# A change to a kernel

A Trainium2 kernel in raw Bass. Each change is traced through the code before it is run; then its result is given, and at the end why.

## The inputs

From the reference program:

~~~python
D_MODEL = 1024
BATCH = 1
SEQ = 512
DEPTH = 2
HEAD_DIM = 64
QBLOCK = 128
N_A = 8
N_B = 8
N_B_KV = 2
WINDOW = 128
N_C = 8
N_IDX = 8
D_IDX = 32
TOPK_MAX = 256
N_D = 8
Q_LORA = 256
KV_LORA = 128
QK_NOPE = 64
QK_ROPE = 32
V_DIM = 64
ROPE_THETA = 10000.0
REL_BUCKETS = 32
REL_MAX_EXACT = 16
REL_MAX_DIST = 128
REL_SLOTS = N_B + N_C
D_FF = 4 * D_MODEL
EPS = 1e-6
EVEN_SIZES = (N_A * HEAD_DIM, N_A * HEAD_DIM, N_A * HEAD_DIM, N_A,
              N_B * HEAD_DIM, N_B_KV * HEAD_DIM, N_B_KV * HEAD_DIM)
EVEN_IN = sum(EVEN_SIZES)
EVEN_OUT = N_A * HEAD_DIM + N_B * HEAD_DIM
ODD_SIZES = (N_C * HEAD_DIM, HEAD_DIM, HEAD_DIM,
             N_IDX * D_IDX, D_IDX, N_IDX,
             Q_LORA, KV_LORA, QK_ROPE)
ODD_IN = sum(ODD_SIZES)
ODD_OUT = N_C * HEAD_DIM + N_D * V_DIM
kernel_name = "hybrid_fox_swa_dsa_mla_trunk"
_drawn_inputs = setup_inputs
def setup_inputs(seed: int = 0) -> dict:
    key = jax.random.key(seed)
    ks = jax.random.split(key, 20)
    NE = (DEPTH + 1) // 2
    NO = DEPTH // 2
    f32 = jnp.float32
    def nrm(k, shape, fan_in):
        return jax.random.normal(k, shape, f32) * (fan_in ** -0.5)
    def gain(k, shape):
        return 1.0 + 0.02 * jax.random.normal(k, shape, f32)
    return {
        "x": jax.random.normal(ks[0], (BATCH, SEQ, D_MODEL), f32),
        "norm_mix_e": gain(ks[1], (NE, D_MODEL)),
        "w_in_e": nrm(ks[2], (NE, D_MODEL, EVEN_IN), D_MODEL),
        "b_forget": 2.0 + 0.5 * jax.random.normal(ks[3], (NE, N_A), f32),
        "sink_logits": 0.5 * jax.random.normal(ks[4], (NE, N_B), f32),
        "w_out_e": nrm(ks[5], (NE, EVEN_OUT, D_MODEL), EVEN_OUT),
        "norm_mix_o": gain(ks[6], (NO, D_MODEL)),
        "w_in_o": nrm(ks[7], (NO, D_MODEL, ODD_IN), D_MODEL),
        "norm_cq": gain(ks[8], (NO, Q_LORA)),
        "norm_ckv": gain(ks[9], (NO, KV_LORA)),
        "w_uq": nrm(ks[10], (NO, Q_LORA, N_D * (QK_NOPE + QK_ROPE)), Q_LORA),
        "w_ukv": nrm(ks[11], (NO, KV_LORA, N_D * (QK_NOPE + V_DIM)), KV_LORA),
        "w_out_o": nrm(ks[12], (NO, ODD_OUT, D_MODEL), ODD_OUT),
        "norm_mlp": gain(ks[13], (DEPTH, D_MODEL)),
        "w_mlp1": nrm(ks[14], (DEPTH, D_MODEL, D_FF), D_MODEL),
        "w_mlp2": nrm(ks[15], (DEPTH, D_FF, D_MODEL), D_FF),
        "rel_bias": 0.5 * jax.random.normal(ks[16], (REL_BUCKETS, REL_SLOTS), f32),
        "norm_final": gain(ks[17], (D_MODEL,)),
    }
def setup_inputs(seed=0):
    import zlib
    import numpy as np
    out = dict(_drawn_inputs(seed))
    spreads = {}
    factors = {'norm_mix_e': 4.436,
     'sink_logits': 8.0,
     'norm_mix_o': 5.97,
     'norm_cq': 8.0,
     'norm_ckv': 8.0,
     'norm_final': 2.868}
    for name, (base, spread) in spreads.items():
        noise = np.random.default_rng([zlib.crc32(name.encode()), seed]).standard_normal(out[name].shape)
        drawn = base * np.exp(spread * noise) if base else spread * noise
        out[name] = __import__('jax').numpy.asarray(drawn.astype(out[name].dtype))
    for name, factor in factors.items():
        out[name] = (out[name] * factor).astype(out[name].dtype)
    return out
~~~

## The kernel

This version passes the check below. Parts that the changes do not touch are left out, as marked.

~~~python
from contextlib import ExitStack
import numpy as np
import concourse.bass as bass
from concourse import mybir
F32 = mybir.dt.float32
F32R = mybir.dt.float32r
BF16 = mybir.dt.bfloat16
ALU = mybir.AluOpType
ACT = mybir.ActivationFunctionType
AX = mybir.AxisListType
P = 128
D = 1024
KT = D // P
S = 512
NQ = S // P
# ... lines 16 to 19 left out
TAKEN = -3e38
HD = 64
NH = 8
W = 128
N_IDX, D_IDX = 8, 32
# ... lines 25 to 28 left out
ROPE = 32
# ... lines 30 to 32 left out
C_LEN, B_LEN = S + P - 1, 2 * W + P - 1
# ... lines 34 to 68 left out
SQ_BEFORE = {k: sum(NORM_TILES[1:i]) for i, k in enumerate(NORMS)}
ADD_BEFORE = {k: sum(n - 1 for m, n in zip(NORMS[1:i], NORM_TILES[1:i]) if m != "cq") for i, k in enumerate(NORMS)}
# ... lines 71 to 79 left out
EVEN, ODD = slab_plan()
EVEN_AT = {e[0]: n for n, e in enumerate(EVEN)}
FA = EVEN_AT["fa"]
LEAD = 5
SLABS_AT = {-2: (5,), -1: (6, 7), 0: (8,), 1: (9,), 2: (10, 11), 3: (12,), 4: (13, 14), 5: (15,), 6: (16,), 7: (17,), 9: (18,)}
V_INSIDE = (3, 6, 10, 13)
SPARE_STEP = 12
OUT_TILES_AT = {10: ((0, 0, 1),), 11: ((0, 1, 2),), 12: ((0, 2, 3),), 13: ((0, 3, 4),), 14: ((0, 4, 6),), 15: ((1, 0, 3),)}
LAST_OUT_TILES = ((1, 3, 7), (0, 6, 7), (2, 0, 1))
W_SPARE = 21
SPARE_STEP1 = 28
IDX_TILES = tuple(((3 + (2 + 2 * i) // 8, (2 + 2 * i) % 8), (3 + (3 + 2 * i) // 8, (3 + 2 * i) % 8)) for i in range(N_IDX))
N_IN0 = 0
N_OUT0 = N_IN0 + len(EVEN)
SPLIT0 = len(EVEN) - 1
N_MLP0 = N_OUT0 + KT
N_IN1 = N_MLP0 + 2 * KT * GROUPS
N_OUT1 = N_IN1 + len(ODD)
N_MLP1 = N_OUT1 + KT
N_END = N_MLP1 + 2 * KT * GROUPS
NAR = N_IN1
# ... lines 101 to 103 left out
def trunk(nc, x, norm_mix_e, w_in_e, b_forget, sink_logits, w_out_e, norm_mix_o, w_in_o, norm_cq, norm_ckv,
          w_uq, w_ukv, w_out_o, norm_mlp, w_mlp1, w_mlp2, rel_bias, norm_final,
          c_onehot, c_fixed, c_rope, out):
    with ExitStack() as ctx:
        def sb(name, shape, dt=F32):
# ... lines 109 to 111 left out
        bank = [ctx.enter_context(nc.psum_tensor(f"bank{i}", [P, 512], F32)) for i in range(8)]
# ... lines 113 to 120 left out
        xT = sb("xT", [P, KT, S])
# ... lines 122 to 138 left out
        probs = sb("probs", [P, 2, 1280])
        probT_h = sb("probT_h", [P, 1280], F32R)
        probT_l = sb("probT_l", [P, 1280], F32R)
        score = sb("score", [P, 1152])
# ... lines 143 to 150 left out
        rsum = sb("rsum", [P, 2, 4])
        widx = sb("widx", [P, NQ, N_IDX])
        best8 = sb("best8", [P, 3, 8])
        fin = sb("fin", [P, 4, NQ])
        x_sums = sb("x_sums", [P, NQ])
# ... lines 156 to 165 left out
        def pair_slot():
            return {"q": tiles(2), "q2": tiles(2), "k1": tiles(2), "k2": tiles(2), "v": tiles(NQ, 2 * P)}
        pairs = [pair_slot(), pair_slot()]
        kb = (tiles(2), tiles(2))
        vb = tiles(NQ, 2 * P)
# ... lines 171 to 181 left out
        vd = tiles(NQ, 2 * NH * HD)
# ... lines 183 to 185 left out
        cq = (tiles(2), tiles(2))
        ckv = (take(S), take(S))
        kc = (take(S), take(S))
        vc = tiles(NQ, P)
        w_spare1 = (wuq[0][:, 0, :], wuq[0][:, 1, :])
        qi = (qd[0], qd[1])
        ki = (kd[0][:, 0, :], kd[1][:, 0, :])
        kr = [[kd[a][HD * (1 - e):HD * (2 - e), e, :] for e in range(2)] for a in range(2)]
        rstd_odd = mask_c[:, 0:2 * S].bitcast(F32)
        relu = probs[:, 1, 0:1152]
        SC = {1: (0, 256), 2: (256, 384), 3: (640, 512)}
        praw = probs[:, :, :].rearrange("p a b -> p (a b)")
        uq_raw = praw[:, 0:1536].rearrange("p (k n) -> p k n", k=2)
        ukv_raw = praw[:, 1536:2560]
        tbuf_flat = tbuf[:, :, :].rearrange("p a b -> p (a b)")
        x_tok = [(praw[:, 0:512], praw[:, 512:1024]), (praw[:, 1024:1536], praw[:, 1536:2048]),
                 (tbuf_flat[:, 0:512], tbuf_flat[:, 512:1024]), (score[:, 0:512], score[:, 512:1024])]
        x_rows = (praw[:, 0:1024], praw[:, 1024:2048], tbuf_flat, score[:, 0:1024])
        otok = praw[:, 0:2048].rearrange("p (a n) -> p a n", a=2)
        qc_raw = [rope[:, :], strip_raw[:, 0, :], strip_raw[:, 1, :], rstd[:, :]]
        diag = [sqsum, sq[:, 1, :]]
# ... lines 207 to 210 left out
        w_scaled = rstd_q[0:N_IDX, :]
# ... lines 212 to 216 left out
        x_loaded = [sem(f"x_loaded{a}") for a in range(NQ)]
# ... lines 218 to 229 left out
        slab_taken = sem("slab_taken")
# ... lines 231 to 252 left out
        scores_ready = sem("scores_ready")
# ... lines 254 to 276 left out
        low_lo = sem("low_lo")
        wi_scaled = sem("wi_scaled")
        wi_turned = sem("wi_turned")
        widx_ready = sem("widx_ready")
        idx_ready = sem("idx_ready")
        relu_ready = sem("relu_ready")
        idx_added = sem("idx_added")
# ... lines 284 to 290 left out
        qi_lo = sem("qi_lo")
# ... lines 292 to 324 left out
        def weights_of(n):
            def block(w, col, width=P, row=0, rows=D):
                return w[row:row + rows, col:col + width].rearrange("(k p) n -> p k n", p=P)
            if n < N_OUT0:
                name, col = EVEN[n]
                return block(w_in_e[0], col, NH if name == "fa" else P)
# ... lines 331 to 443 left out
        N_LOW = len(low_pieces())
# ... lines 445 to 448 left out
        def _(sp):
            def load_slab(n, src=None):
# ... lines 451 to 453 left out
                if n == NAR:
                    w = w_in_o[0]
                    dst = raw[:, n % 2, :].rearrange("p (k n) -> p k n", k=KT)
                    for c0, c1, d0 in ((896, 960, 0), (1320, 1352, 64), (1336, 1352, 96), (1320, 1336, 112)):
                        sp.dma_start(dst[:, :, d0:d0 + c1 - c0],
                                     w[:, c0:c1].rearrange("(k p) n -> p k n", p=P)).then_inc(raw_loaded[n % 2], 16)
# ... lines 460 to 482 left out
            def load_strip(j):
# ... lines 484 to 486 left out
                if attention(j) == "B":
                    row, off, width, c0 = j % NH, C_LEN, 2 * W, 2
                else:
                    row, off, width, c0 = NH + j % NH, 0, S, 0
                src = bias_rows[row:row + 1, off:off + width + P - 1]
                src = bass.AP(src.tensor, src.offset, [[1, P], [1, width]])
                sp.dma_start(strip_raw[:, slot, c0:c0 + width], src).then_inc(strip_loaded[slot], 16)
# ... lines 494 to 537 left out
        def _(pe):
            mm = nc.tensor.matmul
            def product(dst, lhs, rhs, start=True, stop=True, check=True):
                mm(dst, lhs[0], rhs[0], start=start, stop=False, skip_group_check=not check)
                mm(dst, lhs[0], rhs[1], start=False, stop=False, skip_group_check=not check)
                return mm(dst, lhs[1], rhs[0], start=False, stop=stop, skip_group_check=not check)
# ... lines 544 to 579 left out
            def spread(norm):
                pe.wait_ge(diag_ready, NORMS.index(norm) + 1)
                mm(bank[0][:, :], ones[:, :], sq[:, 0, :], start=True, stop=True).then_inc(spread_done, 1)
            def turn_values(n, b):
                pe.wait_ge(slab_taken, n + 1)
# ... lines 585 to 588 left out
            def mlp_group(n0, H0, norm, g):
                base = n0 + 16 * g
                for s in range(2 * KT):
                    n = base + s
                    pe.wait_ge(slab_taken, n - 3)
# ... lines 594 to 604 left out
            def scores(j):
# ... lines 606 to 624 left out
                for i, (blk, b, col, width, _) in enumerate(units(j)):
# ... lines 626 to 628 left out
                    qs = slice(P * blk, P * (blk + 1))
                    last_in_bank = i + 1 == len(units(j)) or units(j)[i + 1][1] != b
                    if kind == "B":
# ... lines 632 to 634 left out
                        c0 = 0 if width == 258 else 128
# ... lines 636 to 648 left out
                    else:
# ... lines 650 to 659 left out
                        else:
# ... lines 661 to 664 left out
                            if blk:
                                c0, w = SC[blk]
# ... lines 667 to 678 left out
            def turn_probs(j, parts_of=lambda kind: range(4)):
                slot = j % 2
                if j == 0:
                    pe.wait_ge(slab_taken, 3)
                if j == 2 * NH:
                    pe.wait_ge(slab_taken, N_OUT1)
# ... lines 685 to 690 left out
                for i in parts_of(attention(j)):
                    kt, b, col, q0, nq = parts[i]
# ... lines 693 to 745 left out
            def latent_query(h):
                if h == 0:
                    pe.wait_ge(p_lo, SPLIT0 + 4)
                    pe.wait_ge(low_lo, N_LOW)
                else:
                    pe.wait_ge(dq_taken, h)
                if h == 2:
                    pe.wait_ge(slab_taken, N_IN1 + 8)
                if h >= 3 and h % 2:
                    pe.wait_ge(dk_taken, (h + 1) // 2)
                for k in range(2):
                    last = product(query_bank(h)[:, :],
# ... lines 758 to 760 left out
            def latent_keys(t):
# ... lines 762 to 765 left out
                product(key_bank(t)[:, :], (wuk[0][:, P * t:P * (t + 1)], wuk[1][:, P * t:P * (t + 1)]),
# ... lines 767 to 779 left out
            def first_slab(n, norm_part=None, after=KT - 1):
                if n >= 4:
                    pe.wait_ge(slab_taken, n - 1 if n >= 6 else n - 3)
                if n >= 6 and is_v(n - 2):
                    pe.wait_ge(p_lo, placed(n - 2))
                rows = HD if n == FA else P
                slab(n, n % 2, pj(n)[0:rows, :], (xh, xl), (lambda k: pe.wait_ge(xg_lo, k + 1)) if n == 0 else None,
                     width=rows, norm_part=norm_part, after=after)
            def turn_own(n):
                pe.wait_ge(slab_taken, n + 1)
                for a in range(NQ):
                    last = nc.tensor.transpose(pj(n)[:, P * a:P * (a + 1)], tbuf[:, n % 2, P * a:P * (a + 1)], ident[:, :])
                last.then_inc(vt_ready, 1)
            def first_out_tiles(i, k0, k1):
                if i < 2:
                    pe.wait_ge(slab_taken, N_OUT0 - 1 + i)
# ... lines 796 to 829 left out
            def out_projection(n0, last):
# ... lines 831 to 838 left out
                for n in range(n0 + 2, n0 + KT):
                    if n >= n0 + 4:
                        pe.wait_ge(slab_taken, n - 3)
# ... lines 842 to 844 left out
            for a in range(NQ):
# ... lines 846 to 855 left out
            def bias_products():
                pe.wait_ge(setup_loaded, 16 * N_SETUP)
                for c in range(2):
                    last = mm(bank[1 + c][0:2 * NH, :], table, onehot[:, 512 * c:512 * (c + 1)], start=True, stop=True)
# ... lines 860 to 872 left out
            for n in range(N_OUT0 + 3, N_OUT0 + KT):
                if n >= N_OUT0 + 4:
                    pe.wait_ge(slab_taken, n - 3)
# ... lines 876 to 879 left out
            def input_slab(i, hooks={}):
                n = N_IN1 + i
                pe.wait_ge(slab_taken, n - 3)
                slab(n, n % 2, pj(n)[:, :], (xh, xl), (lambda k: pe.wait_ge(xg_lo, 2 * KT + k + 1)) if i == 0 else None,
                     hooks=hooks)
            input_slab(0, {4: lambda: sum_squares("mix_o")})
            input_slab(1, {3: lambda: spread("mix_o")})
            input_slab(2)
            pe.wait_ge(slab_taken, N_IN1)
            slab_tiles(N_IN1 + 3, range(2), range(KT))
            pe.wait_ge(wi_scaled, 1)
            for a in range(NQ):
                last = nc.tensor.transpose(bank[3][:, 8 * a:8 * a + 8], w_scaled[:, P * a:P * (a + 1)],
                                           ident[0:8, 0:8])
            last.then_inc(wi_turned, 1)
            for i in range(N_IDX):
                r = 32 * (i % 4)
                if i == 0:
                    pe.wait_ge(ki_lo, 1)
                if i == 1:
                    pe.wait_ge(ki_spread, 1)
                if i % 4 == 0:
                    pe.wait_ge(qi_lo, i // 4 + 1)
                for blk in (1, 2, 3):
                    if i:
                        pe.wait_ge(relu_ready, 3 * (i - 1) + blk)
                    w = SC[blk][1]
                    qs = slice(P * blk, P * (blk + 1))
                    product(bank[blk - 1][:, 0:w], (qi[0][r:r + 32, i // 4, qs], qi[1][r:r + 32, i // 4, qs]),
                            (ki[0][r:r + 32, 0:w], ki[1][r:r + 32, 0:w])).then_inc(idx_ready, 1)
                for m, k in IDX_TILES[i]:
                    if k == 0:
                        pe.wait_ge(slab_taken, N_IN1 + m - 3)
                    slab_tiles(N_IN1 + m, [k], range(KT))
            slab_tiles(N_IN1 + 5, range(2, KT), range(KT))
            def latent_values(a):
                if a == 0:
                    pe.wait_ge(p_lo, SPLIT0 + 3)
                    pe.wait_ge(low_lo, N_LOW)
                if a >= 2:
                    pe.wait_ge(dv_lo, a - 1)
                ts = slice(P * a, P * (a + 1))
                product(bank[1 + a % 2][:, :], (ckv[0][:, ts], ckv[1][:, ts]), wuv).then_inc(dv_ready, 1)
            pe.wait_ge(relu_ready, 3 * N_IDX)
            def cq_read():
                pe.wait_ge(norm_ready, NORMS.index("cq") + 1)
                sum_squares("ckv")
            def first_latents():
                heads(2 * NH, 4 * NH, steps1[:1])
            input_slab(6, {2: lambda: sum_squares("cq")})
            input_slab(7, {1: lambda: spread("cq"), 6: cq_read})
            pe.wait_ge(widx_ready, 1)
            turn_values(N_IN1 + 6, 3)
# ... lines 933 to 942 left out
            pe.wait_ge(slab_taken, N_END)
            sum_squares("final")
            pe.wait_ge(xg_hi, XG_BEFORE["final"] + KT)
            for a in range(NQ):
                for half in range(2):
# ... lines 948 to 950 left out
                    for k in range(4):
                        last = nc.tensor.transpose(bank[1 + i % 6][:, P * k:P * (k + 1)],
                                                   xT[:, 4 * half + k, P * a:P * (a + 1)], ident[:, :])
                    last.then_inc(fin_turned, 1)
        @block.scalar
        def _(act):
            def copy(dst, src, scale=1.0):
                return nc.scalar.activation(dst, src, ACT.Copy, scale=scale)
# ... lines 959 to 967 left out
            def split_slab(n):
                if n < N_END:
                    split(n % 2, raw_count(n), n - 1 if n >= 2 else None)
# ... lines 971 to 990 left out
            def normed_hi(norm, m):
                copy(normed(norm)[0][:, m, :], xT[:, m, :], gain[:, GAIN[norm] + m:GAIN[norm] + m + 1]).then_inc(xg_hi, 1)
            def projected(p, name, n, parts=range(2)):
                t = tbuf[:, n % 2, :]
                if name[0] == "v":
# ... lines 996 to 1000 left out
                    b = pj(n)[:, :].rearrange("p (a e c) -> p a e c", a=NQ, e=2)
                    copy(v_halves(v_tile(name))[0], b).then_inc(p_hi, 1)
                    return
                act.wait_ge(slab_taken, n + 1)
                if name[0:2] in ("ka", "qa"):
# ... lines 1006 to 1013 left out
                    else:
                        for e in parts:
                            rows = slice(HD * e, HD * (e + 1))
                            copy(own["q"][rows, e, :], t[rows, :])
                            last = copy(own["q2"][HD:P, e, :], t[rows, :])
                    if 1 in parts:
                        last.then_inc(p_hi, 1)
                elif name[0:2] == "qb":
# ... lines 1022 to 1024 left out
                    for e in parts:
                        rows = slice(HD * e, HD * (e + 1))
                        last = copy(qb[i % 2][rows, e, :], t[rows, :])
# ... lines 1028 to 1035 left out
                elif name == "nar":
                    copy(ki[0][0:32, :], t[0:32, :]).then_inc(p_hi, 1)
                    copy(w_scaled, t[32:32 + N_IDX, :], float(N_IDX ** -0.5)).then_inc(wi_scaled, 1)
                    for r in range(32, P, 32):
                        copy(ki[0][r:r + 32, :], t[0:32, :])
                elif name == "kv":
# ... lines 1042 to 1044 left out
                    b = bank[3][:, :].rearrange("p (a c) -> p a c", a=NQ)
# ... lines 1046 to 1052 left out
                else:
                    i = int(name[2])
                    copy(qi[0][:, i, :], t).then_inc(p_hi, 1)
# ... lines 1056 to 1064 left out
            def mlp_group(n0, H0, g, norm=None, low=False):
                for s in range(2 * KT):
# ... lines 1067 to 1072 left out
                    elif norm:
                        m = s - KT
                        square(norm, m, xT[:, m, :], (slab_taken, n + 1))
                        if norm == "final":
                            copy(xT[:, m, :], xT[:, m, :], gain[:, GAIN[norm] + m:GAIN[norm] + m + 1]).then_inc(xg_hi, 1)
# ... lines 1078 to 1100 left out
            def probs_hi(s, parts=range(3)):
                for k, (b, c0, w) in enumerate(pt_banks(s)):
# ... lines 1103 to 1107 left out
                    copy(probT_h[:, 512 * k:512 * k + w], bank[b][:, c0:c0 + w]).then_inc(pt_hi, 1)
# ... lines 1109 to 1138 left out
            def late_query(i):
                act.wait_ge(slab_taken, N_OUT1)
                copy(xh[0:HD, i, :], qc_raw[i][0:HD, :])
                copy(xl[HD:P, i, :], qc_raw[i][HD:P, :]).then_inc(late_hi, 1)
            def latent_key_hi(h):
# ... lines 1144 to 1147 left out
                rows = slice(HD * e, HD * (e + 1))
                copy(kd[0][rows, e, :], tbuf[rows, 1, :]).then_inc(dk_hi, 1)
# ... lines 1150 to 1153 left out
            def first_step(s):
# ... lines 1155 to 1168 left out
                for n in slabs_of(s):
                    split_slab(n + 2)
# ... lines 1171 to 1196 left out
            def out_projection(n0, norm):
                for m in range(KT):
                    n = n0 + m
                    act.wait_ge(slab_done, n + 1)
                    if m > 2:
                        split_slab(n + 2)
                    elif m == 1:
                        split_slab(n0 + 3)
                        split(n0 % 2, raw_count(n0 + 4), n0 + 1)
                    square(norm, m, xT[:, m, :], (slab_taken, n + 1))
# ... lines 1207 to 1212 left out
            for key, src in (("mix_e", norm_mix_e[0]), ("mlp0", norm_mlp[0]), ("mix_o", norm_mix_o[0]),
                             ("mlp1", norm_mlp[1]), ("final", norm_final), ("cq", norm_cq[0]), ("ckv", norm_ckv[0])):
                rows = src.shape[0] // P
                act.dma_start(g_rows[GAIN[key]:GAIN[key] + rows, :], src.rearrange("(t p) -> t p", p=P))\
# ... lines 1217 to 1223 left out
            split_slab(0)
# ... lines 1225 to 1229 left out
            for m in range(KT):
                if m in (0, 4):
                    act.wait_ge(x_copied_v, 2 * NQ - 1 + m // 4)
# ... lines 1233 to 1238 left out
            split_slab(2)
# ... lines 1240 to 1245 left out
            split_slab(3)
# ... lines 1247 to 1249 left out
            split_slab(4)
# ... lines 1251 to 1253 left out
            split_slab(5)
# ... lines 1255 to 1259 left out
            split_slab(6)
# ... lines 1261 to 1269 left out
            split_slab(N_IN1 + 2)
            projected(p0, "nar", N_IN1)
            split_slab(N_IN1 + 3)
            projected(p0 + 1, "qi0", N_IN1 + 1)
            act.wait_ge(ki_lo, 1)
            for r in range(32, P, 32):
                last = copy(ki[1][r:r + 32, :], f32(ki[1][0:32, :]))
            last.then_inc(ki_spread, 1)
            projected(p0 + 2, "qi1", N_IN1 + 2)
            for i in range(N_IDX):
                for blk in (1, 2, 3):
                    c0, w = SC[blk]
                    act.wait_ge(idx_ready, 3 * i + blk)
                    if i:
                        act.wait_ge(idx_added, 3 * (i - 1) + blk)
                    else:
                        act.wait_ge(low_lo, N_LOW)
                    nc.scalar.activation(relu[:, c0:c0 + w], bank[blk - 1][:, 0:w], ACT.Relu,
                                         scale=float(D_IDX ** -0.5)).then_inc(relu_ready, 1)
                if i in (1, 5):
                    split_slab(N_IN1 + 4 + i // 4)
                if i == 4:
                    projected(p0 + 3, "cq0", N_IN1 + 3)
            split_slab(N_IN1 + 6)
            projected(p0 + 4, "cq1", N_IN1 + 4)
            act.wait_ge(kr_rotated, 2)
            copy(kr[0][1], kr64)
            copy(kr[0][0], kr64).then_inc(kr_hi, 1)
            act.wait_ge(kr_lo, 1)
            copy(kr[1][0], f32(kr[1][1])).then_inc(kr_ready, 1)
            def latent_values_hi(a):
                act.wait_ge(diag_ready, NORMS.index("ckv") + 1)
# ... lines 1302 to 1306 left out
            split_slab(N_IN1 + 7)
            root("cq")
            split_slab(N_IN1 + 8)
# ... lines 1310 to 1315 left out
            split_slab(N_IN1 + 9)
            heads(2 * NH, 4 * NH, steps[:1])
            split_slab(N_IN1 + 10)
# ... lines 1319 to 1323 left out
            split_slab(N_OUT1)
# ... lines 1325 to 1327 left out
            split_slab(N_OUT1 + 1)
# ... lines 1329 to 1335 left out
            for a in range(NQ):
# ... lines 1337 to 1341 left out
        def _(pool):
# ... lines 1343 to 1355 left out
            def low(m):
                for i, (src, dst) in enumerate(low_pieces()[m::KT]):
                    pool.wait_ge(low_hi, low_before(m) + i + 1)
                    sub(dst[1], src, dst[0].bitcast(F32)).then_inc(low_lo, 1)
            def prepare(j):
                slot, h = j % 2, j % NH
                if attention(j) == "A":
# ... lines 1363 to 1366 left out
                    nc.gpsimd.tensor_scalar(pairs[(h // 2) % 2]["q2"][0:64, h % 2, :], rstd_q[0:64, :], gate[:, 2 + h:3 + h],
                                            gate[:, 2 + NH + h:3 + NH + h], ALU.mult, ALU.add).then_inc(prep_ready, 1)
# ... lines 1369 to 1400 left out
            def diagonal(j):
# ... lines 1402 to 1404 left out
                nc.gpsimd.tensor_tensor(diag[j % 2].rearrange("p (a c) -> p a c", a=NQ),
                                        ident.unsqueeze(1).to_broadcast([P, NQ, P]),
                                        rsum[:, j % 2, :].unsqueeze(2).to_broadcast([P, NQ, P]),
                                        ALU.mult).then_inc(diag_made, 1)
# ... lines 1409 to 1419 left out
            def split_key(h):
# ... lines 1421 to 1426 left out
                rows = slice(HD * e, HD * (e + 1))
                sub(kd[1][rows, e, :], tbuf[rows, 1, :], kd[0][rows, e, :].bitcast(F32)).then_inc(dk_lo, 1)
# ... lines 1429 to 1434 left out
            def cut_future():
                pool.wait_ge(score_clear, 1)
                for blk in (1, 2, 3):
                    c0 = SC[blk][0] + P * blk
                    last = nc.gpsimd.affine_select(out=score[:, c0:c0 + P], in_=score[:, c0:c0 + P], compare_op=ALU.is_ge,
                                                   fill=NEG, base=0, pattern=[[-1, P]], channel_multiplier=1)
                last.then_inc(causal_cut, 1)
            def split_key_index():
                pool.wait_ge(p_hi, SPLIT0 + 1)
                sub(ki[1][0:32, :], tbuf[0:32, N_IN1 % 2, :], ki[0][0:32, :].bitcast(F32)).then_inc(ki_lo, 1)
            def split_query_index(i):
                pool.wait_ge(p_hi, SPLIT0 + i + 2)
                sub(qi[1][:, i, :], tbuf[:, (N_IN1 + i + 1) % 2, :], qi[0][:, i, :].bitcast(F32)).then_inc(qi_lo, 1)
# ... lines 1448 to 1497 left out
        def _(dve):
# ... lines 1499 to 1504 left out
            def mean_squares(norm, sums):
                width = {"cq": Q_LORA, "ckv": KV_LORA}.get(norm, D)
                dve.wait_ge(sum_ready, NORMS.index(norm) + 1)
                own.link(v.tensor_scalar(fin[:, 0, :], sums, 1.0 / width, EPS, ALU.mult, ALU.add))
                v.reciprocal(fin[:, 1, :], fin[:, 0, :]).then_inc(rec_ready, 1)
            def refined_root(norm):
                ms, b, y = fin[:, 0, :], fin[:, 1, :], fin[:, 2, :]
                dve.wait_ge(root_ready, NORMS.index(norm) + 1)
                own.link(v.scalar_tensor_tensor(b, y, -0.5, y, ALU.mult, ALU.mult))
                own.link(v.tensor_tensor(b, b, ms, ALU.mult))
                own.link(v.scalar_tensor_tensor(fin[:, 3, :], b, 1.5, y, ALU.add, ALU.mult))
            def token_factors(norm):
                mean_squares(norm, bank[0][:, 0:NQ])
                refined_root(norm)
            def diagonal(norm):
                for a in range(NQ):
                    last = v.tensor_scalar(sq[:, 0, P * a:P * (a + 1)], ident, fin[:, 3, a:a + 1], None, ALU.mult)
# ... lines 1522 to 1525 left out
            def take_factors(norm, dst, factor=None):
# ... lines 1527 to 1529 left out
                else:
                    last = v.tensor_tensor(dst, bank[0][:, :], factor, ALU.mult)
# ... lines 1532 to 1536 left out
            def take_slab(n, scale=1.0, dst=None):
                dve.wait_ge(slab_done, n + 1)
                if n in (N_IN1 + 2, N_IN1 + 3, N_IN1 + 4) and dst is None:
# ... lines 1540 to 1543 left out
                    else:
                        dve.wait_ge(qi_lo, n - N_IN1 - 2)
# ... lines 1546 to 1549 left out
                v.scalar_tensor_tensor(tbuf[:, n % 2, :] if dst is None else dst, pj(n)[:, :], scale, rstd[:, :], ALU.mult, ALU.mult)\
                    .then_inc(slab_taken, 1)
            def add_squares(norm, m):
# ... lines 1553 to 1555 left out
                v.tensor_tensor(sqsum[:, :], sqsum[:, :], sq[:, m % 2, :], ALU.add).then_inc(sq_added, 1)
            def normed_lo(norm, m):
# ... lines 1558 to 1560 left out
                v.scalar_tensor_tensor(lo, xT[:, m, :], gain[:, GAIN[norm] + m:GAIN[norm] + m + 1],
                                       f(hi), ALU.mult, ALU.subtract).then_inc(xg_lo, 1)
            def projected(p, name, n):
                t = tbuf[:, n % 2, :]
                if name == "fa":
                    dve.wait_ge(gate_hi, 1)
                    own.link(sub(rstd_q[32:64, :], rstd_q[32:64, :], pairs[0]["k2"][32:64, 0, :]))
                    for own_pair in pairs:
                        for e in range(2):
                            last = v.tensor_scalar(own_pair["k2"][0:64, e, :], rstd_q[0:64, :], gate[:, 0:1], gate[:, 1:2],
                                                   ALU.mult, ALU.add)
# ... lines 1572 to 1574 left out
                if name[0] == "v":
                    hi, lo = v_halves(v_tile(name))
                    last = sub(lo, pj(n)[:, :].rearrange("p (a e c) -> p a e c", a=NQ, e=2), hi)
                elif name[0:2] == "ka":
                    own_pair = pairs[int(name[2]) % 2]
                    for e in range(2):
                        rows = slice(HD * e, HD * (e + 1))
                        last = sub(own_pair["k2"][HD:P, e, :], t[rows, :], own_pair["k1"][rows, e, :])
                elif name[0:2] in ("qa", "qb"):
                    i = int(name[2])
                    to = pairs[i % 2]["q"] if name[1] == "a" else qb[i % 2]
                    for e in range(2):
                        rows, other = slice(HD * e, HD * (e + 1)), slice(HD * (1 - e), HD * (2 - e))
                        last = sub(to[other, e, :], t[rows, :], to[rows, e, :])
                elif name == "kb":
                    for kv in range(2):
                        rows = slice(HD * kv, HD * (kv + 1))
                        for d in range(2):
                            last = sub(kb[1][HD * d:HD * (d + 1), kv, :], t[rows, :], kb[0][rows, kv, :])
                elif name == "kv":
                    b = bank[3][:, :].rearrange("p (a c) -> p a c", a=NQ)
                    last = sub(vc[:, :, HD:P], b[:, :, HD:P], vc[:, :, 0:HD])
                elif name[0:2] == "cq" or name == "ckv":
# ... lines 1598 to 1601 left out
                    last = v.scalar_tensor_tensor(lo, t, gain[:, g:g + 1], f(hi), ALU.mult, ALU.subtract)
                last.then_inc(p_lo, 1)
            t0, t1 = probs[0:64, 1, 0:512], probs[0:64, 1, 512:1024]
            s0, s1, q0 = sq[0:64, 0, :], sq[0:64, 1, :], rstd_q[0:64, :]
            def gate_taken():
                dve.wait_ge(slab_done, FA + 1)
                dve.wait_ge(setup_loaded, 16 * N_SETUP)
                own.link(v.tensor_tensor(t0, pj(FA)[0:64, :], rstd[0:64, :], ALU.mult))
                v.tensor_scalar(t0, t0, bfor[0:64, :], None, ALU.add).then_inc(slab_taken, 1)
                dve.wait_ge(slab_taken, FA + 1)
                v.scalar_tensor_tensor(s0, t0, -1.0, t0, ALU.mult, ALU.min).then_inc(fg_in, 1)
            def gate_after_exp():
                dve.wait_ge(fg_out, 1)
                own.link(v.tensor_scalar(s0, s1, 1.0, None, ALU.add))
                own.link(v.scalar_tensor_tensor(t1, s0, -1.0, s1, ALU.add, ALU.subtract))
                v.tensor_scalar(q0, s0, -0.5, 1.5, ALU.mult, ALU.add).then_inc(fg_in, 1)
            def gate_after_log():
# ... lines 1619 to 1621 left out
                own.link(v.tensor_tensor(t1, t1, q0, ALU.mult))
                own.link(v.tensor_tensor(s1, s1, t1, ALU.subtract))
                own.link(v.scalar_tensor_tensor(t0, t0, 0.0, s1, ALU.min, ALU.subtract))
                v.tensor_tensor_scan(q0, s0, t0, 0.0, ALU.mult, ALU.add).then_inc(fg_in, 1)
                dve.wait_ge(fg_in, 3)
            def mlp_group(n0, H0, g, norm=None):
                for s in range(2 * KT):
# ... lines 1629 to 1631 left out
                    if s < KT:
                        H = 8 * g + (H0 + s)
                        t, h = tbuf[:, s % 2, :], sq[:, s % 2, :]
                        v.tensor_tensor(t, ps, rstd[:, :], ALU.mult).then_inc(slab_taken, 1)
                        dve.wait_ge(slab_taken, n + 1)
                        if s >= 2:
                            dve.wait_ge(h_lo, H - 1)
                        v.scalar_tensor_tensor(h, t, 0.0, t, ALU.max, ALU.mult).then_inc(h32, 1)
                        dve.wait_ge(h_hi, H + 1)
                        sub(hid[1][:, s, :], h, hid[0][:, s, :]).then_inc(h_lo, 1)
                    else:
                        m = s - KT
                        v.tensor_tensor(xT[:, m, :], ps, xT[:, m, :], ALU.add).then_inc(slab_taken, 1)
# ... lines 1645 to 1654 left out
            def out_projection(n0, norm):
                for m in range(KT):
                    dve.wait_ge(slab_done, n0 + m + 1)
                    v.tensor_tensor(xT[:, m, :], pj(n0 + m)[:, :], xT[:, m, :], ALU.add).then_inc(slab_taken, 1)
                    if m:
                        add_squares(norm, m)
                    normed_lo(norm, m)
            def maxima(j):
                if j >= 2:
                    dve.wait_ge(exp_done, 3 * (j - 1))
                us = units(j)
                for i, (blk, b, col, w, _) in enumerate(us):
                    dve.wait_ge(scores_ready, 3 * j + b + 1)
                    m = v.reduce_max(negmax[:, j % 2, blk:blk + 1], bank[b][:, col:col + w], AX.X, negate=True)
                    if i + 1 == len(us) or us[i + 1][1] != b:
                        m.then_inc(max_ready, 1)
            def sums(j):
                dve.wait_ge(exp_done, 3 * (j + 1))
                if j >= 2 * NH + 2:
                    dve.wait_ge(diag_made, j - 2 * NH - 1)
                elif j >= 2:
                    dve.wait_ge(probs_ready, 4 * (j - 1))
                v.reciprocal(rsum[:, j % 2, :], expsum[:, j % 2, :]).then_inc(rsum_ready, 1)
            def normalise(j):
                sums(j)
                dve.wait_ge(rsum_ready, j + 1)
                for blk, _, _, w, pc in units(j):
                    pr = probs[:, j % 2, pc:pc + w]
                    v.tensor_scalar(pr, pr, rsum[:, j % 2, blk:blk + 1], None, ALU.mult).then_inc(probs_ready, 1)
            def probs_lo(s, parts=range(3)):
                for k, (b, c0, w) in enumerate(pt_banks(s)):
# ... lines 1686 to 1688 left out
                    c = slice(512 * k, 512 * k + w)
                    sub(probT_l[:, c], bank[b][:, c0:c0 + w], probT_h[:, c]).then_inc(pt_lo, 1)
            def outputs_summed(s):
# ... lines 1692 to 1694 left out
                v.tensor_tensor(o, out_bank(s)[HD:P, :], o, ALU.add).then_inc(o_sum, 1)
# ... lines 1696 to 1723 left out
            def heads(first, last, steps):
                for s in steps:
# ... lines 1726 to 1739 left out
                    if s - FIRST_ROUND_STEP == ROUNDS - EARLY_ROUNDS - 1:
                        v.tensor_scalar(mask_c[:, :], score[:, :], 0.5 * TAKEN, NEG, ALU.is_gt, ALU.mult)\
                            .then_inc(mask_ready, 1)
            def take_latent_query(h):
                scale = float((HD + ROPE) ** -0.5)
# ... lines 1745 to 1750 left out
                v.scalar_tensor_tensor(tbuf[:, 0, :], query_bank(h)[:, :], scale, factor, ALU.mult, ALU.mult)\
                    .then_inc(dq_taken, 1)
            def take_latent_keys(t):
# ... lines 1754 to 1758 left out
                v.tensor_tensor(tbuf[:, 1, :], key_bank(t)[:, :], rstd_k[:, :], ALU.mult).then_inc(dk_taken, 1)
            def top8():
                for blk in (1, 2, 3):
                    c0, w = SC[blk]
                    last = v.max(best8[:, blk - 1, :], score[:, c0:c0 + w])
                own.link(last)
                for blk in (1, 2, 3):
                    c0, w = SC[blk]
                    last = v.match_replace(score[:, c0:c0 + w], best8[:, blk - 1, :], score[:, c0:c0 + w], TAKEN)
                own.link(last)
            def rotate(t):
                a, b = sq[64:96, 0, :], sq[64:96, 1, :]
                v.tensor_tensor(a, t[64:96, :], rope[64:96, :], ALU.mult)
                own.link(v.tensor_tensor(b, t[96:128, :], rope[96:128, :], ALU.mult))
                for r in (0, ROPE):
                    v.tensor_tensor(kr64[r:r + ROPE, :], a, b, ALU.add).then_inc(kr_rotated, 1)
# ... lines 1775 to 1777 left out
            for half, a in ((0, 0), (1, 0), (0, 1), (1, 1), (0, 2), (1, 2), (0, 3), (1, 3)):
                dve.wait_ge(x_turned, 2 * a + half + 1)
                v.tensor_copy(xT[:, 4 * half:4 * half + 4, P * a:P * (a + 1)],
                              bank[2 * a + half][:, :].rearrange("p (k c) -> p k c", k=4)).then_inc(x_copied_v, 1)
            dve.wait_ge(x_copied_v, 2 * NQ)
# ... lines 1783 to 1810 left out
            p0 = SPLIT0
            v.memset(score[:, :], 0.0).then_inc(score_clear, 1)
            rsqrt("mix_o", rstd[:, :])
            take_slab(N_IN1)
            dve.wait_ge(slab_taken, N_IN1 + 1)
            rotate(tbuf[:, N_IN1 % 2, :])
            take_slab(N_IN1 + 1)
            take_slab(N_IN1 + 2)
            dve.wait_ge(wi_turned, 1)
            v.tensor_copy(widx[:, :, :].rearrange("p a b -> p (a b)"), bank[3][:, 0:NQ * N_IDX]).then_inc(widx_ready, 1)
            dve.wait_ge(widx_ready, 1)
            dve.wait_ge(low_lo, N_LOW)
            dve.wait_ge(causal_cut, 1)
            for i in range(N_IDX):
                if i == 4:
                    take_slab(N_IN1 + 3)
                if i == 6:
                    projected(p0 + 3, "cq0", N_IN1 + 3)
                for blk in (1, 2, 3):
                    c0, w = SC[blk]
                    dve.wait_ge(relu_ready, 3 * i + blk)
                    if i:
                        dve.wait_ge(idx_added, 3 * (i - 1) + blk)
                    v.scalar_tensor_tensor(score[:, c0:c0 + w], relu[:, c0:c0 + w], widx[:, blk, i:i + 1],
                                           score[:, c0:c0 + w], ALU.mult, ALU.add).then_inc(idx_added, 1)
            dve.wait_ge(idx_added, 3 * N_IDX)
            def latent_values_lo(a):
                dve.wait_ge(dv_hi, a + 1)
                hi, lo = v_halves(vd)
                v.scalar_tensor_tensor(lo[:, a], bank[1 + a % 2][:, :].rearrange("p (h c) -> p h c", h=NH), fin[:, 3, a:a + 1],
                                       f(hi[:, a]), ALU.mult, ALU.subtract).then_inc(dv_lo, 1)
            steps = head_steps(2 * NH, 4 * NH)
            take_slab(N_IN1 + 4)
            top8()
            projected(p0 + 4, "cq1", N_IN1 + 4)
# ... lines 1846 to 1878 left out
            for a in range(NQ):
# ... lines 1880 to 1882 left out
                v.tensor_scalar(otok[:, a % 2, 0:512], bank[1 + (2 * a) % 6][:, :], fin[:, 3, a:a + 1], None, ALU.mult)\
# ... lines 1884 to 1900 left out
~~~

## The check

Each version is built for the chip and then run in the instruction-level simulator with its race detector on. The run must end, and the outputs must be finite and agree with the reference within bounds. A version can fail by a data race, a semaphore race, a deadlock, NaN or inf, wrong values, a read of memory that it has not written, or a refusal by the build. The simulator fills memory that was never written with NaN and refuses most reads of bytes that still belong to an earlier tile. The race detector takes semaphore waits and drains, with what follows from them, as order. Queue order serves between TensorE's matmuls and transposes, except in the row-tile case below; on another engine it does not order a compute instruction's write after an earlier compute instruction's read, whatever the distance. It also counts as data races, when nothing orders them, two engines on one PSUM bank and 32-partition quadrant, reads included; two matmuls from different row tiles of one tiling mode into one bank and quadrant; and two Pool instructions in which different Q7 cores both read or both write the same 16 partitions, the cores being counted from each operand's start partition. A wait on an engine's compute instruction covers its earlier compute instructions. Most reads of SBUF or PSUM bytes last written under another tensor's name are refused, padding included.

## Change 1, to the kernel above

~~~diff
--- before.py
+++ after.py
@@ -1665,6 +1665,7 @@
                 us = units(j)
                 for i, (blk, b, col, w, _) in enumerate(us):
                     dve.wait_ge(scores_ready, 3 * j + b + 1)
+                    v.tensor_tensor_reduce(bank[b][:, col:col + w], bank[b][:, col:col + w], xT[:, 0, 0:w], -1.0, 3e38, ALU.add, ALU.min, rsum[:, j % 2, blk:blk + 1])
                     m = v.reduce_max(negmax[:, j % 2, blk:blk + 1], bank[b][:, col:col + w], AX.X, negate=True)
                     if i + 1 == len(us) or us[i + 1][1] != b:
                         m.then_inc(max_ready, 1)
~~~

### Trace

1. The diff has one hunk, in `maxima(j)` on the Vector engine. It adds, per unit, `v.tensor_tensor_reduce(bank[b][:, col:col + w], bank[b][:, col:col + w], xT[:, 0, 0:w], -1.0, 3e38, ALU.add, ALU.min, rsum[:, j % 2, blk:blk + 1])`. It touches PSUM bank b (read and write), `xT` tile 0 (read) and `rsum` slot j % 2, column blk (write). No semaphore is added or removed.

2. Operand legality. Output and first input are F32 in PSUM, so the output meets the 4-byte write rule of the Trainium skill's PSUM page. The second input is `xT`, declared `[P, KT, S]` in SBUF, so only one tensor input comes from PSUM. `w` stays within one 512-column bank, so `xT[:, 0, 0:w]` is inside S = 512. `rsum` is `[P, 2, 4]`, and blk runs over 0..3, so its column exists. All operands start at partition 0, so no quadrant differs. Nothing printed gives the build a ground to refuse. The argument order reads as destination, two inputs, scale, initial value, two ops, accumulator output; the Trainium skill does not say whether the builder takes it that way.

3. Is the PE product into the bank ordered before the new write? The line above is `dve.wait_ge(scores_ready, 3 * j + b + 1)`. For j = 0, b = 0 it waits for 1, for b = 2 it waits for 3. For j = 9, b = 1 it waits for 29. The old `reduce_max` read the bank after the same wait, and every unit of a bank is covered, since the wait goes by bank. The write after the matmul is ordered.

4. Is ScalarE kept off the bank meanwhile? The exponent reads the bank after `max_ready`, which is raised by the last `reduce_max` in the bank. The new instruction for each unit stands before that `reduce_max` on the queue, and a wait on an engine's compute instruction covers its earlier compute instructions. That closes for the ScalarE side.

5. Is the new write ordered before the next Vector instruction? For j = 0 and the first unit, the sequence is:
   - `dve.wait_ge(scores_ready, 1)`
   - `tensor_tensor_reduce` writes `bank[b][:, col:col + w]`, with no `then_inc` and no `own.link`
   - `v.reduce_max(negmax[:, 0, blk:blk + 1], bank[b][:, col:col + w], ...)` reads exactly those bytes.
   
   No wait, semaphore or drain stands between the last two. The same holds for a middle trip and the last j, since the loop body has no other wait. The Trainium skill's VectorE page states that the per-op DRAIN does not make a same-engine read-after-write safe. The kernel follows this elsewhere: `own.link(v.tensor_scalar(s0, s1, 1.0, None, ALU.add))` precedes the instruction that reads `s0`, and `dve.wait_ge(rsum_ready, j + 1)` stands between the reciprocal and its reader. The new pair has nothing of the kind, so the detector has an unordered write and read of one PSUM range.

6. The accumulator target. `rsum[:, j % 2, blk:blk + 1]` is later fully overwritten by `v.reciprocal(rsum[:, j % 2, :], expsum[:, j % 2, :])` in `sums(j)`. Before that, is the previous content's last read finished? Before the added write `maxima(j)` waits for `dve.wait_ge(exp_done, 3 * (j - 1))`, which for j = 2 is 3, that is the exponents of head 0, and then for `scores_ready`. The read of `rsum` slot 0 by `normalise(0)` is guarded by `probs_ready` in `sums`, and by `diag_made` for the Pool reader, neither of which `maxima` waits for. The order of steps in `first_step` and `heads` is left out, so whether other waits cover it cannot be settled; it is a second possible race on `rsum`.

7. `xT` tile 0. It is written by Vector or ScalarE in the residual adds and in the final gain, and attention sits between those. The Vector writes of `xT` at the start are followed by `dve.wait_ge(x_copied_v, 2 * NQ)`. No fault is seen here.

8. Values. If the instruction ran in perfect order, the bank would hold -(score + xT), not the score. `reduce_max` and the exponent would then work from altered logits, and the result would be finite but wrong. The output write is therefore not a harmless side effect. That fault is met at the final comparison, after any race report.

9. Weighing. The unordered bank write and `reduce_max` read of step 5 occurs on every schedule at the very first unit of head 0, ahead of the `rsum` question and ahead of the wrong values of step 8. The forecast is a data race on the PSUM bank between the added instruction and the reduction after it.

Verdict before the run: it fails with a data race (chance of passing: 2 in 100).

### Result

The version failed with a data race.

~~~text
RaceCondition: Single-core race (core 0)
READ(bank0) without proper synchronization with prior op WRITE(bank0) which is DVE instruction #57, but this READ is only synchronized with DVE instructions through #54.
Prior Instruction I-8108 : DVE TENSOR_TENSOR_REDUCE_ADD_MIN wait:S[scores_ready]>=1 out=[dt.float32@bank0_set:[[512, 128], [1, 128]], dt.float32@rsum_set:[[8, 128], [1, 1]]] in=[dt.float32@bank0_set:[[512, 128], [1, 128]], dt.float32@xT_set:[[4096, 128], [1, 128]], 300000000000000000000000000000000000000, -1] isa_opcode=174 verify=True op_name=TENSOR_TENSOR_REDUCE_ADD_MIN rd1_en=True subdim=0 shape=CustomDveShape.TTSS imm2=0.0 row=1 perf_max=0 stateful=False 
Current Instruction I-8109 : DVE TensorReduce out=[dt.float32@negmax_set:[[8, 128], [1, 1]]] in=[dt.float32@bank0_set:[[512, 128], [1, 128]]] op=AluOpType.max axis=AxisListType.X negate=True 
~~~

## Why change 1 failed

Another version passed the same check. Against the failing version (the hunks that bear on the fault; 6 others are left out):

~~~diff
--- before.py
+++ after.py
@@ -1665,7 +1669,6 @@
                 us = units(j)
                 for i, (blk, b, col, w, _) in enumerate(us):
                     dve.wait_ge(scores_ready, 3 * j + b + 1)
-                    v.tensor_tensor_reduce(bank[b][:, col:col + w], bank[b][:, col:col + w], xT[:, 0, 0:w], -1.0, 3e38, ALU.add, ALU.min, rsum[:, j % 2, blk:blk + 1])
                     m = v.reduce_max(negmax[:, j % 2, blk:blk + 1], bank[b][:, col:col + w], AX.X, negate=True)
                     if i + 1 == len(us) or us[i + 1][1] != b:
                         m.then_inc(max_ready, 1)
~~~

The added `tensor_tensor_reduce` writes `bank[b][:, col:col + w]`. The next Vector instruction, `v.reduce_max(... bank[b][:, col:col + w] ...)`, reads the same bytes. The only wait in the loop, `dve.wait_ge(scores_ready, 3 * j + b + 1)`, stands before both and orders neither against the other. The new instruction has no `then_inc` and no `own.link`. The message names the pair: I-8108, which waited for `scores_ready` >= 1, wrote 128 columns of bank0. I-8109 read them while synchronized with DVE only through #54, and the write is #57.

The message reports the missing synchronization, and the rule is on the Trainium skill's VectorE page: the DRAIN after a Vector op does not make a same-engine read-after-write safe; here a semaphore wait or an explicit drain was needed between the two.

The repair deletes the `tensor_tensor_reduce` line. That cures the fault, since `reduce_max` again reads only matmul output guarded by `scores_ready`. The other 6 hunks of that diff are not printed; they are given as not bearing on the fault.

A chip would be at risk too. The page measured stale reads between adjacent Vector ops, though not on this PSUM pair. Even in perfect order the bank would hold logits altered by `xT` (not run).

The trace in hindsight. The forecast was right, and step 5 decided it with the exact pair. The counts recompute: 3 * 0 + 0 + 1 = 1, 3 * 0 + 2 + 1 = 3, 3 * 9 + 1 + 1 = 29, and 3 * (2 - 1) = 3.
The result settles step 2's doubt: the build accepted the call, and the message lists `rsum_set` as second output.
Step 4's exponent wait on `max_ready` and step 7's placing of attention rest partly on left-out lines. Step 8's "-(score + xT)" guesses how -1.0 enters; that the logits are overwritten does not depend on it. Step 6's `rsum` doubt stays open (not run). The passing version has neither fault, since the added line is gone.

To carry over. When an instruction is inserted directly before a reader on the Vector engine, check whether it writes what that reader takes. If it does, look for a semaphore wait or link between the two, because a wait before both orders neither against the other.
